# A change to a kernel

A Trainium2 kernel in Tile. Each change is traced through the code before it is run; then its result is given, and at the end why.

## The inputs

From the reference program:

~~~python
D_MODEL = 1024
BATCH = 1
SEQ = 512
DEPTH = 2
CHUNK = 64
Q_BLOCK = 128
D_MIX = D_MODEL
SSD_WIDTH = D_MIX // 2
SSD_HEAD_DIM = 64
SSD_HEADS = SSD_WIDTH // SSD_HEAD_DIM
SSD_GROUPS = 2
SSD_HPG = SSD_HEADS // SSD_GROUPS
SSD_STATE = 128
SSD_CONV = 4
SSD_CONV_DIM = SSD_WIDTH + 2 * SSD_GROUPS * SSD_STATE
SSD_IN = SSD_WIDTH + SSD_CONV_DIM + SSD_HEADS
FOX_WIDTH = D_MIX // 4
FOX_HEAD_DIM = 64
FOX_HEADS = FOX_WIDTH // FOX_HEAD_DIM
FOX_IN = 3 * FOX_WIDTH + FOX_HEADS
SCONV_WIDTH = D_MIX - SSD_WIDTH - FOX_WIDTH
SCONV_K = 3
SCONV_IN = 3 * SCONV_WIDTH
D_IN_PROJ = SSD_IN + FOX_IN + SCONV_IN
D_FF = 2816
ALPHA = (2 * DEPTH) ** 0.25
BETA = (8 * DEPTH) ** -0.25
LN_EPS = 1e-5
RMS_EPS = 1e-5
N_SUB = 3
kernel_name = "hybrid_ssd_fox_shortconv_macaron_deepnorm_adaln"
_first_inputs = setup_inputs
_narrow_inputs = setup_inputs
~~~

The reference program's inputs, by name, type and shape:

~~~text
x: float32 [1, 512, 1024]
c: float32 [1, 1024]
ln_in_g: float32 [1024]
ln_in_b: float32 [1024]
ada_w: float32 [2, 1024, 9216]
ada_b: float32 [2, 9216]
ffn1_w_in: float32 [2, 1024, 5632]
ffn1_w_out: float32 [2, 2816, 1024]
mix_w_in: float32 [2, 1024, 3084]
mix_w_out: float32 [2, 1024, 1024]
ssd_conv_w: float32 [2, 4, 1024]
ssd_conv_b: float32 [2, 1024]
ssd_dt_bias: float32 [2, 8]
ssd_a_log: float32 [2, 8]
ssd_d: float32 [2, 8]
ssd_norm_g: float32 [2, 512]
fox_f_bias: float32 [2, 4]
sconv_w: float32 [2, 3, 256]
ffn2_w_in: float32 [2, 1024, 5632]
ffn2_w_out: float32 [2, 2816, 1024]
ln_g: float32 [2, 3, 1024]
ln_b: float32 [2, 3, 1024]
~~~

## The kernel

This version passes the check below.

~~~python
from contextlib import ExitStack
import concourse.bass as bass
import concourse.tile as tile
from concourse import mybir
from concourse._compat import with_exitstack
from concourse.masks import make_identity
F32 = mybir.dt.float32
F32R = mybir.dt.float32r
BF16 = mybir.dt.bfloat16
AF = mybir.ActivationFunctionType
ALU = mybir.AluOpType
AX = mybir.AxisListType
P = 128
D = 1024
T = 512
NT = T // P
KD = D // P
DFF = 2816
NPAIR = DFF // 256
DEPTH = 2
ALPHA = (2 * DEPTH) ** 0.25
LN_EPS = 1e-5
RMS_EPS = 1e-5
NEG = -1.0e30
NLONG = 30
NTMP = 7
NW = 6
WSZ = 1072
C_Z, C_XS, C_B, C_C, C_DT = 0, 512, 1024, 1280, 1536
C_Q, C_K, C_V, C_F = 1544, 1800, 2056, 2312
C_SB, C_SC, C_SX = 2316, 2572, 2828
@with_exitstack
def trunk(ctx, tc, x, c, ln_in_g, ln_in_b, ada_w, ada_b, ffn1_w_in, ffn1_w_out,
          mix_w_in, mix_w_out, ssd_conv_w, ssd_conv_b, ssd_dt_bias, ssd_a_log,
          ssd_d, ssd_norm_g, fox_f_bias, sconv_w, ffn2_w_in, ffn2_w_out,
          ln_g, ln_b, out):
    nc = tc.nc
    pe, dve, act, pool, sp = nc.tensor, nc.vector, nc.scalar, nc.gpsimd, nc.sync
    const = ctx.enter_context(tc.tile_pool(name="const", bufs=1))
    rawp = ctx.enter_context(tc.tile_pool(name="rawp", bufs=2))
    adap = ctx.enter_context(tc.tile_pool(name="adap", bufs=2))
    whp = ctx.enter_context(tc.tile_pool(name="whp", bufs=NW))
    wlp = ctx.enter_context(tc.tile_pool(name="wlp", bufs=NW))
    lp = ctx.enter_context(tc.tile_pool(name="lp", bufs=NLONG))
    tp = ctx.enter_context(tc.tile_pool(name="tp", bufs=NTMP))
    hp = ctx.enter_context(tc.tile_pool(name="hp", bufs=1))
    sm = ctx.enter_context(tc.tile_pool(name="sm", bufs=4))
    psa = ctx.enter_context(tc.tile_pool(name="psa", bufs=4, space=bass.MemoryType.PSUM))
    psb = ctx.enter_context(tc.tile_pool(name="psb", bufs=4, space=bass.MemoryType.PSUM))
    def pa(shape, name):
        return psa.tile(shape, F32, tag="a", name=name)
    def pb(shape, name):
        return psb.tile(shape, F32, tag="b", name=name)
    def slot(shape, dt, name):
        return lp.tile(shape, dt, tag="s", name=name)
    def tmp(shape, name, dt=F32):
        return tp.tile(shape, dt, tag="t", name=name)
    def mm3(ps, lh, ll, rh, rl, first, last):
        pe.matmul(ps, ll, rh, start=first, stop=False)
        pe.matmul(ps, lh, rl, start=False, stop=False)
        pe.matmul(ps, lh, rh, start=False, stop=last)
    ident = const.tile([P, P], F32, name="ident")
    make_identity(nc, ident)
    identb = const.tile([P, P], BF16, name="identb")
    dve.tensor_copy(identb, ident)
    ones = const.tile([P, P], F32, name="ones")
    pool.memset(ones, 1.0)
    upper = const.tile([P, P], F32, name="upper")
    pool.affine_select(upper, ones, pattern=[[1, P]], compare_op=ALU.is_ge, fill=0.0,
                       base=0, channel_multiplier=-1)
    slowr = const.tile([P, P], F32R, name="slowr")
    slow = const.tile([P, P], F32, name="slow")
    pool.affine_select(slow, ones, pattern=[[-1, P]], compare_op=ALU.is_gt, fill=0.0,
                       base=0, channel_multiplier=1)
    dve.tensor_copy(slowr, slow)
    negm = tmp([P, P], "negm")
    pool.memset(negm, 0.0)
    negmb = const.tile([P, P], BF16, name="negmb")
    pool.affine_select(negm, negm, pattern=[[-1, P]], compare_op=ALU.is_ge, fill=NEG,
                       base=0, channel_multiplier=1)
    dve.tensor_copy(negmb, negm)
    selr = const.tile([4, 4, P], F32R, name="selr")
    dve.tensor_copy(selr, ident[0:4, 0:4].unsqueeze(2).to_broadcast([4, 4, P]))
    mhalf = const.tile([P, 2], F32, name="mhalf")
    pool.memset(mhalf, -0.5)
    sgn12 = const.tile([P, 12], F32, name="sgn12")
    pool.memset(sgn12[:, 0:4], -1.0)
    pool.memset(sgn12[:, 4:12], 1.0)
    cT = const.tile([P, KD], F32, name="cT")
    sp.dma_start(cT, c.rearrange("o (p k) -> p (o k)", k=KD))
    act.activation(cT, cT, AF.Silu)
    xt = [const.tile([P, D], F32, name=f"x{t}") for t in range(NT)]
    def load_x(t):
        sp.dma_start(xt[t], x[0, t * P:(t + 1) * P, :])
    R_CW, R_CB, R_SW, NROW = 72, 104, 112, 118
    vT = [const.tile([P, NROW], F32, name=f"vT{l}") for l in range(DEPTH)]
    lnT = const.tile([P, 112], F32, name="lnT")
    def rows_v(l):
        rows = slot([NROW, P], F32, f"rows{l}")
        act.dma_start(rows[0:72, :], ada_b[l].rearrange("(r p) -> r p", p=P))
        act.dma_start(rows[R_CW:R_CB, :], ssd_conv_w[l].rearrange("k (c p) -> (k c) p", p=P))
        act.dma_start(rows[R_CB:R_SW, :], ssd_conv_b[l].rearrange("(c p) -> c p", p=P))
        act.dma_start(rows[R_SW:NROW, :], sconv_w[l].rearrange("k (c p) -> (k c) p", p=P))
        ps = pb([P, NROW], f"pvt{l}")
        pe.transpose(ps, rows, ident[0:NROW, 0:NROW])
        dve.tensor_copy(vT[l], ps)
    def rows_ln():
        rows = slot([112, P], F32, "rowsl")
        act.dma_start(rows[0:8, :], ln_in_g.rearrange("(r p) -> r p", p=P))
        act.dma_start(rows[8:16, :], ln_in_b.rearrange("(r p) -> r p", p=P))
        act.dma_start(rows[16:64, :], ln_g.rearrange("l j (r p) -> (l j r) p", p=P))
        act.dma_start(rows[64:112, :], ln_b.rearrange("l j (r p) -> (l j r) p", p=P))
        ps = pb([P, 112], "plnt")
        pe.transpose(ps, rows, ident[0:112, 0:112])
        dve.tensor_copy(lnT, ps)
    bias12, na12, dbc = [], [], []
    def small_loads(l):
        b = const.tile([P, 12], F32, name=f"bias12{l}")
        act.dma_start(b[:, 0:4], fox_f_bias[l].partition_broadcast(P))
        act.dma_start(b[:, 4:12], ssd_dt_bias[l].partition_broadcast(P))
        bias12.append(b)
        na = const.tile([P, 12], F32, name=f"na12{l}")
        act.dma_start(na[:, 4:12], ssd_a_log[l].partition_broadcast(P))
        act.activation(na[:, 4:12], na[:, 4:12], AF.Exp)
        dve.tensor_scalar(na[:, 4:12], na[:, 4:12], -1.0, None, op0=ALU.mult)
        pool.memset(na[:, 0:4], -1.0)
        na12.append(na)
        d = const.tile([P, 8], F32, name=f"dbc{l}")
        act.dma_start(d, ssd_d[l].partition_broadcast(P))
        dbc.append(d)
    gates = {}
    aff = {}
    modA = [None] * 7
    modB = [None] * 7
    def ada_acc(l, col):
        w = ada_w[l].rearrange("(p k) f -> p k f", k=KD)
        acc = [slot([P, 512], F32, f"acc{l}_{col}_{h}") for h in range(2)]
        for k in range(KD):
            raw = adap.tile([P, D], F32, tag="ra", name=f"ra{l}_{col}_{k}")
            sp.dma_start(raw, w[:, k, col:col + D])
            for h in range(2):
                rk = raw[:, h * 512:(h + 1) * 512]
                if k == 0:
                    dve.tensor_scalar(acc[h], rk, cT[:, 0:1], None, op0=ALU.mult)
                else:
                    dve.scalar_tensor_tensor(acc[h], rk, cT[:, k:k + 1], acc[h],
                                             op0=ALU.mult, op1=ALU.add)
            yield acc
    def new_mod(s):
        modA[s] = const.tile([P, KD], F32, name=f"modA{s}")
        modB[s] = const.tile([P, KD], F32, name=f"modB{s}")
    def mod_finish(s, a, b, psc, pss):
        l, j = divmod(s, 3)
        g0, b0 = (0, 8) if s == 0 else (8 + 8 * s, 56 + 8 * s)
        r = j * 24
        sc, sh = modA[s][:, a:b], modB[s][:, a:b]
        mt = sm.tile([P, KD], F32, tag="mtmp", name="mtmp")[:, a:b]
        dve.scalar_tensor_tensor(sc, psc, 1.0, vT[l][:, r + 8 + a:r + 8 + b], op0=ALU.add, op1=ALU.add)
        dve.tensor_tensor(sh, pss, vT[l][:, r + a:r + b], ALU.add)
        dve.tensor_tensor(mt, sc, lnT[:, b0 + a:b0 + b], ALU.mult)
        dve.tensor_tensor(sh, sh, mt, ALU.add)
        dve.tensor_tensor(sc, sc, lnT[:, g0 + a:g0 + b], ALU.mult)
    def ada_ss(s):
        l, j = divmod(s, 3)
        new_mod(s)
        pres = []
        for which in (1, 0):
            acc = None
            for acc in ada_acc(l, (j * 3 + which) * D):
                yield
            ps = pb([P, KD], f"pm{s}_{which}")
            for k in range(KD):
                pe.matmul(ps[:, k:k + 1], acc[k // 4][:, (k % 4) * P:(k % 4 + 1) * P], ones[:, 0:1],
                          start=True, stop=True)
            if which == 1:
                sc = sm.tile([P, KD], F32, tag="sc", name="sc", bufs=2)
                dve.tensor_copy(sc, ps)
                ps = sc
            pres.append(ps)
        mod_finish(s, 0, KD, *pres)
    def ada_first(h):
        w = ada_w[0].rearrange("(p k) f -> p k f", k=KD)
        raws = []
        for which, pl, tag in ((1, whp, "wh"), (0, wlp, "wl")):
            c0 = which * D + h * 512
            if h == 0:
                for u in range(4):
                    raw = pl.tile([P, 2, 512], F32, tag=tag, name=f"rf{h}_{which}_{u}")
                    sp.dma_start(raw, w[:, 2 * u:2 * u + 2, c0:c0 + 512])
                    raws += [raw[:, 0, :], raw[:, 1, :]]
            else:
                for k in range(KD):
                    raw = slot([P, 512], F32, f"rf{h}_{which}_{k}")
                    sp.dma_start(raw, w[:, k, c0:c0 + 512])
                    raws.append(raw)
        return raws
    def ada_first_sum(h, raws):
        pres = []
        for which in (1, 0):
            r = raws[(1 - which) * KD:(2 - which) * KD]
            acc = tmp([P, 512], f"af{h}_{which}")
            dve.tensor_scalar(acc, r[0], cT[:, 0:1], None, op0=ALU.mult)
            for k in range(1, KD):
                dve.scalar_tensor_tensor(acc, r[k], cT[:, k:k + 1], acc, op0=ALU.mult, op1=ALU.add)
            ps = pb([P, 4], f"pmf{h}_{which}")
            for k in range(4):
                pe.matmul(ps[:, k:k + 1], acc[:, k * P:(k + 1) * P], ones[:, 0:1], start=True, stop=True)
            if which == 1:
                sc = sm.tile([P, KD], F32, tag="sc", name="sc", bufs=2)
                dve.tensor_copy(sc[:, 0:4], ps)
                ps = sc[:, 0:4]
            pres.append(ps)
        mod_finish(0, h * 4, h * 4 + 4, *pres)
    def ada_gate(s):
        l, j = divmod(s, 3)
        col = (j * 3 + 2) * D
        gate = [slot([P, 512], F32, f"gate{s}_{h}") for h in range(2)]
        for h in range(2):
            sp.dma_start(gate[h], ada_b[l, col + h * 512:col + h * 512 + 512].partition_broadcast(P))
        acc = None
        for acc in ada_acc(l, col):
            yield
        for h in range(2):
            ps = pb([P, 512], f"pg{s}_{h}")
            pe.matmul(ps, ones, acc[h], start=True, stop=True)
            dve.tensor_tensor(gate[h], ps, gate[h], ALU.add)
        gates[s] = gate
    def ln_vectors(s):
        g, b = (ln_in_g, ln_in_b) if s == 0 else (ln_g[(s - 1) // 3, (s - 1) % 3], ln_b[(s - 1) // 3, (s - 1) % 3])
        for n, v in (("g", g), ("b", b)):
            for h in range(2):
                a = slot([P, 512], F32, f"ln{n}{s}_{h}")
                act.dma_start(a, v[h * 512:(h + 1) * 512].partition_broadcast(P))
                aff[s, n, h] = a
    pending = []
    def tick(n=1):
        while pending and n:
            try:
                next(pending[0])
                n -= 1
            except StopIteration:
                pending.pop(0)
    def drain():
        while pending:
            tick()
    def load(w, c0, r0, k, n, name):
        raw = rawp.tile([P, 2048], F32, tag="raw", name="r" + name)
        v = raw[:, :k * n].rearrange("p (k f) -> p k f", f=n)
        sp.dma_start(v, w[r0:r0 + k * P, c0:c0 + n].rearrange("(k p) f -> p k f", p=P))
        return v
    def split(v, name):
        a, b = v.shape[1], v.shape[2]
        wh = whp.tile([P, WSZ], F32R, tag="wh", name="h" + name)[:, :a * b].rearrange("p (a b) -> p a b", b=b)
        wl = wlp.tile([P, WSZ], F32R, tag="wl", name="l" + name)[:, :a * b].rearrange("p (a b) -> p a b", b=b)
        act.activation(wh, v, AF.Copy)
        dve.tensor_tensor(wl, v, wh.bitcast(F32), ALU.subtract)
        return wh, wl
    def cols_unit(w, c0, name):
        v = load(w, c0, 0, KD, 256, name)
        return [split(v[:, :, j * P:(j + 1) * P], f"{name}_{j}") for j in range(2)]
    def rows_unit(w, r0, c0, nk, name):
        v = load(w, c0, r0, nk, 512, name)
        return [split(v[:, 2 * j:2 * j + 2, :], f"{name}_{j}") for j in range(nk // 2)]
    hT = [None, None]
    def new_hT(s):
        hT[0] = hp.tile([P, KD, T], F32R, tag="hh", name=f"hh{s}")
        hT[1] = hp.tile([P, KD, T], F32R, tag="hl", name=f"hl{s}")
    def ln_stat(t, h, st):
        dve.bn_stats(st[:, h, :], xt[t][:, h * 512:(h + 1) * 512])
    def new_st(t):
        return sm.tile([P, 2, 6], F32, tag=f"st{t}", name=f"st{t}", bufs=1)
    def ln_mr(st):
        mv = sm.tile([P, 2], F32, tag="mv", name="mv")
        dve.bn_aggr(mv, st)
        ve = sm.tile([P, 1], F32, tag="ve", name="ve")
        dve.tensor_scalar(ve, mv[:, 1:2], LN_EPS, None, op0=ALU.add)
        rs = sm.tile([P, 1], F32, tag="rs", name="rs")
        pool.tensor_tensor(rs, ve, mhalf[:, 0:1], ALU.pow)
        return mv[:, 0:1], rs
    def finish(t, st):
        mu, rs = ln_mr(st)
        for h in range(2):
            hs = slice(h * 512, (h + 1) * 512)
            xh = xt[t][:, hs]
            dve.scalar_tensor_tensor(xh, xh, mu, aff[6, "g", h], op0=ALU.subtract, op1=ALU.mult)
            dve.scalar_tensor_tensor(xh, xh, rs, aff[6, "b", h], op0=ALU.mult, op1=ALU.add)
            sp.dma_start(out[0, t * P:(t + 1) * P, hs], xh)
    def ln_norm(t, st):
        mu, rs = ln_mr(st)
        dve.tensor_scalar(xt[t], xt[t], mu, rs, op0=ALU.subtract, op1=ALU.mult)
    def modulate(s, t, qq=(0, 1)):
        ts = slice(t * P, (t + 1) * P)
        for q in qq:
            qs = slice(q * 4, q * 4 + 4)
            ps = pb([P, 4, P], f"ptr{s}_{t}_{q}")
            for k in range(4):
                kk = q * 4 + k
                pe.transpose(ps[:, k, :], xt[t][:, kk * P:(kk + 1) * P], ident)
            hf = tmp([P, 4, P], f"hf{s}_{t}_{q}")
            for k in range(4):
                kk = q * 4 + k
                act.activation(hf[:, k, :], ps[:, k, :], AF.Identity,
                               scale=modA[s][:, kk:kk + 1], bias=modB[s][:, kk:kk + 1])
            act.activation(hT[0][:, qs, ts], hf, AF.Copy)
            dve.tensor_tensor(hT[1][:, qs, ts], hf, hT[0][:, qs, ts].bitcast(F32), ALU.subtract)
    def x_affine(s, eng):
        ln_vectors(s)
        for t in range(NT):
            for h in range(2):
                xh = xt[t][:, h * 512:(h + 1) * 512]
                eng.tensor_tensor(xh, xh, aff[s, "g", h], ALU.mult)
                eng.tensor_tensor(xh, xh, aff[s, "b", h], ALU.add)
    def fold(s, ps, t, h, first, half):
        hs = slice(h * 512, (h + 1) * 512)
        gy = tmp([P, 512], "gy")
        if half:
            dve.scalar_tensor_tensor(gy, ps, 0.5, gates[s][h], op0=ALU.mult, op1=ALU.mult)
        else:
            dve.tensor_tensor(gy, ps, gates[s][h], ALU.mult)
        if first:
            dve.scalar_tensor_tensor(xt[t][:, hs], xt[t][:, hs], ALPHA, gy,
                                     op0=ALU.mult, op1=ALU.add)
        else:
            dve.tensor_tensor(xt[t][:, hs], xt[t][:, hs], gy, ALU.add)
    def by_token(ah, al):
        return lambda t: (ah[:, t * P:(t + 1) * P], al[:, t * P:(t + 1) * P])
    def ffn(s, w_in, w_out):
        for gi, grp in enumerate((range(0, 6), range(6, NPAIR))):
            acts = []
            for jp in grp:
                units, banks = [], []
                for which in range(2):
                    if s == 0 and jp == 0:
                        units.append(first_units[which])
                    else:
                        units.append(cols_unit(w_in, which * DFF + jp * 256, f"i{s}_{jp}_{which}"))
                    banks.append([pa([P, T], f"pf{s}_{jp}_{which}_{j}") for j in range(2)])
                    tick(2)
                for (ka, kb) in ((0, 4), (4, 8)) if s == 0 and jp == 0 else ((0, 8),):
                    for (a, b) in ((0, 256), (256, 512)) if jp == 0 and s > 0 else ((0, 512),):
                        for j in range(2):
                            for which in range(2):
                                wh, wl = units[which][j]
                                for k in range(ka, kb):
                                    mm3(banks[which][j][:, a:b], wh[:, k, :], wl[:, k, :],
                                        hT[0][:, k, a:b], hT[1][:, k, a:b], k == 0, k == KD - 1)
                for j in range(2):
                    sg = tmp([P, T], "sg")
                    act.activation(sg, banks[0][j], AF.Silu)
                    af = tmp([P, T], "af")
                    dve.tensor_tensor(af, sg, banks[1][j], ALU.mult)
                    ah = slot([P, T], F32R, f"ah{s}_{jp}_{j}")
                    al = slot([P, T], F32R, f"al{s}_{jp}_{j}")
                    act.activation(ah, af, AF.Copy)
                    dve.tensor_tensor(al, af, ah.bitcast(F32), ALU.subtract)
                    acts.append(by_token(ah, al))
                if jp == 1:
                    x_affine(s, pool)
                    if s == 0:
                        rows_v(1)
                        small_loads(0)
                        small_loads(1)
            last = gi == 1
            if last:
                drain()
                if s == 5:
                    ln_vectors(6)
            out_proj(s, w_out, grp[0] * 256, acts, True, not last, last)
    def out_proj(s, w_out, r0, acts, half, first, last):
        n = len(acts)
        st = [new_st(t) for t in range(NT)] if last else None
        if last and s < 5:
            new_hT(s + 1)
        for h in range(2):
            ws = []
            for a in range(0, n, 4):
                for wh, wl in rows_unit(w_out, r0 + a * P, h * 512, min(4, n - a), f"o{s}_{r0}_{h}_{a}"):
                    ws += [(wh[:, k, :], wl[:, k, :]) for k in range(2)]
            banks = [(pa, pb)[h]([P, 512], f"po{s}_{r0}_{h}_{t}") for t in range(NT)]
            def go(ks, t):
                for k in ks:
                    mm3(banks[t], *acts[k](t), *ws[k], k == 0, k == n - 1)
            nhead = n if not (last and h == 1) else max(0, n - 10)
            for k in range(nhead):
                for t in range(NT):
                    go((k,), t)
            for t in range(NT):
                go(range(nhead, n), t)
                fold(s, banks[t], t, h, first, half)
                if last:
                    ln_stat(t, h, st[t])
                if last and h == 1:
                    if s == 5:
                        finish(t, st[t])
                        continue
                    ln_norm(t, st[t])
                    if t > 0:
                        modulate(s + 1, t - 1)
            if last and h == 1 and s < 5:
                modulate(s + 1, NT - 1)
    def mixer(s, l):
        w_in, w_out = mix_w_in[l], mix_w_out[l]
        def feat(c0, name, epi, halves=False):
            us = cols_unit(w_in, c0, name)
            banks = [pa([P, T], f"pj{name}_{j}") for j in range(2)]
            for (a, b) in (((0, 256), (256, 512)) if halves else ((0, 512),)):
                for j in range(2):
                    wh, wl = us[j]
                    for k in range(KD):
                        mm3(banks[j][:, a:b], wh[:, k, :], wl[:, k, :],
                            hT[0][:, k, a:b], hT[1][:, k, a:b], k == 0, k == KD - 1)
            for j in range(2):
                epi(j, banks[j])
        v_l = vT[l]
        def conv_silu(ci, dst):
            def epi(j, ps):
                cc = ci + j
                w = lambda k: v_l[:, R_CW + k * 8 + cc:R_CW + k * 8 + cc + 1]
                acc = slot([P, T], F32, f"cv{s}_{cc}")
                act.activation(acc, ps, AF.Identity, scale=w(3), bias=v_l[:, R_CB + cc:R_CB + cc + 1])
                for sh in (1, 2, 3):
                    dve.scalar_tensor_tensor(acc[:, sh:], ps[:, :T - sh], w(3 - sh), acc[:, sh:],
                                             op0=ALU.mult, op1=ALU.add)
                silus.append(act.activation(acc, acc, AF.Silu))
                dst[cc] = acc
            return epi
        xbc = {}
        silus = []
        v0 = sm.tile([P, NT, 12], F32, tag="v0", name="v0", bufs=1)
        us = []
        for u in range(2):
            raw = rawp.tile([P, 2048], F32, tag="raw", name=f"rm{s}v{u}")
            v = raw[:, 0:4 * 268].rearrange("p (k f) -> p k f", f=268)
            rs = slice(u * 512, (u + 1) * 512)
            sp.dma_start(v[:, :, 0:260], w_in[rs, C_V:C_V + 260].rearrange("(k p) f -> p k f", p=P))
            sp.dma_start(v[:, :, 260:268], w_in[rs, C_DT:C_DT + 8].rearrange("(k p) f -> p k f", p=P))
            us.append(split(v, f"m{s}v{u}"))
        vv = []
        for t in range(NT):
            ts = slice(t * P, (t + 1) * P)
            ps = pa([P, 268], f"pv{s}_{t}")
            for k in range(KD):
                wh, wl = us[k // 4]
                mm3(ps, hT[0][:, k, ts], hT[1][:, k, ts], wh[:, k % 4, :], wl[:, k % 4, :],
                    k == 0, k == KD - 1)
            dve.tensor_tensor(v0[:, t, :], ps[:, 256:268], bias12[l], ALU.add)
            if t % 2 == 0:
                vv.append(slot([P, 2, 256], F32, f"v{s}_{t}"))
            act.activation(vv[-1][:, t % 2, :], ps[:, 0:256], AF.Copy)
        feat(C_B, f"m{s}b", conv_silu(4, xbc), halves=True)
        feat(C_C, f"m{s}c", conv_silu(6, xbc), halves=True)
        x_affine(s, pool)
        feat(C_XS, f"m{s}x0", conv_silu(0, xbc))
        feat(C_XS + 256, f"m{s}x1", conv_silu(2, xbc))
        btok = []
        for tt in range(2):
            ps = pb([P, 2, 2, P], f"pbt{s}_{tt}")
            for t in range(2):
                for g in range(2):
                    o = (2 * tt + t) * P
                    pe.transpose(ps[:, t, g, :], xbc[4 + g][:, o:o + P], ident)
            b = slot([P, 2, 2, P], F32, f"btok{s}_{tt}")
            act.activation(b, ps, AF.Copy)
            btok.append(b)
        def s48(name):
            return sm.tile([P, NT, 12], F32, tag=name, name=name, bufs=1)
        def b48(v):
            return v[:, None, :].to_broadcast([P, NT, 12])
        av, ee, zz, z2, pp_, dt = (s48(n) for n in ("av", "ee", "zz", "z2", "ppl", "dt"))
        dve.tensor_tensor(v0, v0, b48(sgn12), ALU.mult)
        dve.scalar_tensor_tensor(av, v0, -1.0, v0, op0=ALU.mult, op1=ALU.max)
        ei = act.activation(ee, av, AF.Exp, scale=-1.0)
        for si in silus:
            tc.add_manual_dep(ei.ins, si.ins.name,
                              mybir.DependencyInfo(mybir.DependencyClass.NoSync, mybir.DependencyReason.DATA),
                              reason="one activation table at a time")
        dve.tensor_scalar(av, ee, 2.0, None, op0=ALU.add)
        dve.reciprocal(av, av)
        dve.tensor_tensor(zz, ee, av, ALU.mult)
        dve.tensor_tensor(z2, zz, zz, ALU.mult)
        dve.tensor_scalar(pp_, z2, 1.0 / 17, None, op0=ALU.mult)
        for m in (15, 13, 11, 9, 7, 5, 3):
            dve.scalar_tensor_tensor(pp_, pp_, 1.0 / m, z2, op0=ALU.add, op1=ALU.mult)
        dve.scalar_tensor_tensor(pp_, pp_, 1.0, zz, op0=ALU.add, op1=ALU.mult)
        dve.tensor_scalar(v0, v0, 0.0, None, op0=ALU.max)
        dve.scalar_tensor_tensor(dt, pp_, 2.0, v0, op0=ALU.mult, op1=ALU.add)
        a12 = s48("a12")
        dve.tensor_tensor(a12, dt, b48(na12[l]), ALU.mult)
        dt8 = dt[:, :, 4:12]
        ah, al = s48("a12h"), s48("a12l")
        dve.tensor_copy(ah.bitcast(F32R), a12)
        dve.tensor_tensor(al.bitcast(F32R), a12, ah, ALU.subtract)
        psc = pb([P, 3, NT, 8], f"pcs{s}")
        for i, m in enumerate((upper, ones, slow)):
            pe.matmul(psc[:, i], m, a12[:, :, 4:12], start=True, stop=True)
        edec = sm.tile([P, 3, NT, 8], F32, tag="edec", name="edec", bufs=1)
        act.activation(edec, psc, AF.Exp)
        psf = pb([P, NT, 4], f"pcf{s}")
        pe.matmul(psf, upper, a12[:, :, 0:4], start=True, stop=False)
        for j in range(1, NT):
            pe.matmul(psf[:, j:, :], ones, a12[:, 0:NT - j, 0:4], start=False, stop=j == NT - 1)
        cf = sm.tile([P, NT, 4], F32, tag="cf", name="cf", bufs=1)
        dve.tensor_copy(cf, psf)
        psr = pb([4, T], f"pcr{s}")
        for t in range(NT):
            pe.transpose(psr[:, t * P:(t + 1) * P], cf[:, t, :], ident)
        ncf = tmp([4, T], "ncf")
        dve.tensor_scalar(ncf, psr, -1.0, None, op0=ALU.mult)
        nch = slot([4, T], F32R, "nch")
        ncl = slot([4, T], F32R, "ncl")
        dve.tensor_copy(nch, ncf)
        dve.tensor_tensor(ncl, ncf, nch.bitcast(F32), ALU.subtract)
        xdt, xd = [], []
        for t in range(NT):
            ts = slice(t * P, (t + 1) * P)
            ps = pb([P, 8, 64], f"pxt{s}_{t}")
            for cc in range(4):
                pe.transpose(ps[:, 2 * cc:2 * cc + 2, :], xbc[cc][:, ts], ident)
            if t % 2 == 0:
                xp = adap.tile([P, 2, 8, 64], F32, tag="ra", name=f"xdt{s}_{t}")
            a = xp[:, t % 2]
            b = slot([P, 8, 64], F32, f"xd{s}_{t}")
            dve.tensor_tensor(a, ps, dt8[:, t, :].unsqueeze(2).to_broadcast([P, 8, 64]), ALU.mult)
            dve.tensor_tensor(b, ps, dbc[l].unsqueeze(2).to_broadcast([P, 8, 64]), ALU.mult)
            xdt.append(a)
            xd.append(b)
        zs = []
        def z_proj():
            ws = []
            for u in range(2):
                for wh, wl in rows_unit(w_in, u * 512, C_Z, 4, f"m{s}z{u}"):
                    ws += [(wh[:, k, :], wl[:, k, :]) for k in range(2)]
            banks = [pa([P, 512], f"pz{s}_{t}") for t in range(NT)]
            for t in range(NT):
                ts = slice(t * P, (t + 1) * P)
                for k in range(KD):
                    mm3(banks[t], hT[0][:, k, ts], hT[1][:, k, ts], *ws[k], k == 0, k == KD - 1)
            for t in range(NT):
                z = slot([P, 512], F32, f"zs{s}_{t}")
                act.activation(z, banks[t], AF.Tanh, scale=0.5)
                dve.scalar_tensor_tensor(z, z, 1.0, banks[t], op0=ALU.add, op1=ALU.mult)
                zs.append(z)
        state = []
        yT = []
        ngb_t = slot([P, 512], F32, f"ngb{s}")
        sp.dma_start(ngb_t, ssd_norm_g[l].partition_broadcast(P))
        ms = [None] * NT
        def ssd_decay(i):
            ts = slice(i * P, (i + 1) * P)
            pcb = pb([P, 2, P], f"pbc{s}_{i}")
            for g in range(2):
                pe.matmul(pcb[:, g, :], xbc[4 + g][:, ts], xbc[6 + g][:, ts], start=True, stop=True)
            cbm = tmp([P, 2, P], "cbm")
            dve.tensor_tensor(cbm, pcb, upper[:, None, :].to_broadcast([P, 2, P]), ALU.mult)
            ms[i] = []
            for g in range(2):
                pd = pb([P, 4, P], f"pd{s}_{i}_{g}")
                for n, src in enumerate((ah, al)):
                    am = tmp([P, 4, P], f"am{s}_{i}_{g}_{n}", F32R)
                    pool.tensor_tensor(am, src[:, i, 4 + 4 * g:8 + 4 * g].unsqueeze(2).to_broadcast([P, 4, P]),
                                       upper[:, None, :].to_broadcast([P, 4, P]), ALU.mult)
                    pe.matmul(pd, slowr, am, start=n == 0, stop=n == 1)
                m = tmp([P, 4, P], f"m{s}_{i}_{g}")
                act.activation(m, pd, AF.Exp)
                dve.tensor_tensor(m, m, cbm[:, g:g + 1, :].to_broadcast([P, 4, P]), ALU.mult)
                ms[i].append(m)
        def ssd_state(i):
            xw = tmp([P, 8, 64], f"xw{s}_{i}")
            dve.tensor_tensor(xw, xdt[i], edec[:, 2, i, :].unsqueeze(2).to_broadcast([P, 8, 64]), ALU.mult)
            pss = pb([P, 8, 64], f"pss{s}_{i}")
            for g in range(2):
                pe.matmul(pss[:, 4 * g:4 * g + 4, :], btok[i // 2][:, i % 2, g, :],
                          xw[:, 4 * g:4 * g + 4, :], start=True, stop=True)
            snew = slot([P, 8, 64], F32, f"st{s}_{i}")
            if i == 0:
                act.activation(snew, pss, AF.Copy)
            else:
                dve.tensor_tensor(snew, state[i - 1], edec[:, 1, i, :].unsqueeze(2).to_broadcast([P, 8, 64]),
                                  ALU.mult)
                dve.tensor_tensor(snew, snew, pss, ALU.add)
            state.append(snew)
        def ssd_y(i):
            ts = slice(i * P, (i + 1) * P)
            psy = pb([P, 8, 64], f"py{s}_{i}")
            for h in range(8):
                pe.matmul(psy[:, h, :], ms[i][h // 4][:, h % 4, :], xdt[i][:, h, :], start=True, stop=True)
            dve.tensor_tensor(xd[i], xd[i], psy, ALU.add)
            if i > 0:
                pso = pb([P, 8, 64], f"pyo{s}_{i}")
                for g in range(2):
                    pe.matmul(pso[:, 4 * g:4 * g + 4, :], xbc[6 + g][:, ts],
                              state[i - 1][:, 4 * g:4 * g + 4, :], start=True, stop=True)
                yo = tmp([P, 8, 64], f"yo{s}_{i}")
                dve.tensor_tensor(yo, pso, edec[:, 0, i, :].unsqueeze(2).to_broadcast([P, 8, 64]), ALU.mult)
                dve.tensor_tensor(xd[i], xd[i], yo, ALU.add)
        def ssd_out(i):
            y = xd[i].rearrange("p h d -> p (h d)")
            dve.tensor_tensor(y, y, zs[i], ALU.mult)
            ss = sm.tile([P, 2], F32, tag="ss", name="ss")
            sq = tmp([P, 512], "sq")
            for g in range(2):
                act.activation(sq[:, g * 256:(g + 1) * 256], y[:, g * 256:(g + 1) * 256], AF.Square,
                               scale=0.5, accum_out=ss[:, g:g + 1])
            dve.tensor_scalar(ss, ss, 1.0 / 256, RMS_EPS, op0=ALU.mult, op1=ALU.add)
            rs = sm.tile([P, 2], F32, tag="rs2", name="rs2")
            pool.tensor_tensor(rs, ss, mhalf, ALU.pow)
            for g in range(2):
                gs = slice(g * 256, (g + 1) * 256)
                dve.scalar_tensor_tensor(y[:, gs], y[:, gs], rs[:, g:g + 1], ngb_t[:, gs],
                                         op0=ALU.mult, op1=ALU.mult)
            ps = pb([P, 4, P], f"pyt{s}_{i}")
            for cc in range(4):
                pe.transpose(ps[:, cc, :], y[:, cc * P:(cc + 1) * P], ident)
            yf = tmp([P, 4, P], "yf")
            act.activation(yf, ps, AF.Copy, scale=0.5)
            yh = slot([P, 4, P], F32R, f"yh{s}_{i}")
            yl = slot([P, 4, P], F32R, f"yl{s}_{i}")
            act.activation(yh, yf, AF.Copy)
            dve.tensor_tensor(yl, yf, yh.bitcast(F32), ALU.subtract)
            yT.append((yh, yl))
        qT, kT = [], []
        def q_epi(j, ps):
            q = slot([P, T], F32, f"q{s}_{j}")
            act.activation(q, ps, AF.Copy, scale=0.125)
            qT.append(q)
        def k_epi(j, ps):
            k = slot([P, T], F32, f"k{s}_{j}")
            act.activation(k, ps, AF.Copy)
            kT.append(k)
        fT = []
        def attn(i):
            n = (i + 1) * P
            pso = pb([P, 2, P], f"pfo{s}_{i}")
            probs = [None] * 4
            def scores(h):
                pr, o = h // 2, (h % 2) * 64
                ps = pb([P, T], f"pS{s}_{i}_{h}")
                pe.matmul(ps[:, :n], qT[pr][o:o + 64, i * P:(i + 1) * P], kT[pr][o:o + 64, :n],
                          start=True, stop=False)
                pe.matmul(ps[:, :n], selr[:, h, :], nch[:, :n], start=False, stop=False)
                pe.matmul(ps[:, :n], selr[:, h, :], ncl[:, :n], start=False, stop=False)
                pe.matmul(ps[:, i * P:n], identb, negmb, start=False, stop=True)
                mx = sm.tile([P, 1], F32, tag="mx", name="mx")
                dve.reduce_max(mx, ps[:, :n], axis=AX.X)
                dve.tensor_scalar(mx, mx, -1.0, None, op0=ALU.mult)
                prob = tmp([P, T], "prob")
                sum_ = sm.tile([P, 1], F32, tag="sme", name="sme")
                act.activation(prob[:, :n], ps[:, :n], AF.Exp, bias=mx, accum_out=sum_)
                dve.reciprocal(sum_, sum_)
                dve.tensor_scalar(prob[:, :n], prob[:, :n], sum_, None, op0=ALU.mult)
                probs[h] = prob
            def values(h):
                pr, o = h // 2, (h % 2) * 64
                ps = pb([P, NT, P], f"pPT{s}_{i}_{h}")
                for j in range(i + 1):
                    pe.transpose(ps[:, j, :], probs[h][:, j * P:(j + 1) * P], ident)
                ptt = tmp([P, NT, P], "ptt")
                act.activation(ptt[:, :i + 1, :], ps[:, :i + 1, :], AF.Copy)
                for j in range(i + 1):
                    pe.matmul(pso[o:o + 64, pr, :], vv[j // 2][:, j % 2, h * 64:(h + 1) * 64],
                              ptt[:, j, :], start=j == 0, stop=j == i)
            scores(0)
            for h in range(4):
                if h < 3:
                    scores(h + 1)
                values(h)
            fhl = slot([P, 2, 2, P], F32R, f"fhl{s}_{i}")
            fh, fl = fhl[:, 0], fhl[:, 1]
            act.activation(fh, pso, AF.Copy)
            dve.tensor_tensor(fl, pso, fh.bitcast(F32), ALU.subtract)
            fT.append((fh, fl))
        cS, uS, gT = [], [], []
        def c_epi(j, ps):
            t_ = slot([P, T], F32, f"sc{s}_{j}")
            act.activation(t_, ps, AF.Copy)
            cS.append(t_)
        def x_epi(j, ps):
            u = cS[j]
            dve.tensor_tensor(u, ps, u, ALU.mult)
            w = lambda k: v_l[:, R_SW + 2 * k + j:R_SW + 2 * k + j + 1]
            a = slot([P, T], F32, f"su{s}_{j}")
            dve.tensor_scalar(a, u, w(2), None, op0=ALU.mult)
            for sh in (1, 2):
                dve.scalar_tensor_tensor(a[:, sh:], u[:, :T - sh], w(2 - sh), a[:, sh:],
                                         op0=ALU.mult, op1=ALU.add)
            uS.append(a)
        def b_epi(j, ps):
            a = uS[j]
            dve.tensor_tensor(a, ps, a, ALU.mult)
            gh = slot([P, T], F32R, f"gh{s}_{j}")
            gl = slot([P, T], F32R, f"gl{s}_{j}")
            act.activation(gh, a, AF.Copy)
            dve.tensor_tensor(gl, a, gh.bitcast(F32), ALU.subtract)
            gT.append((gh, gl))
        feat(C_Q, f"m{s}q", q_epi)
        ssd_decay(0)
        ssd_decay(1)
        ssd_state(0)
        ssd_y(0)
        feat(C_K, f"m{s}k", k_epi)
        ssd_decay(2)
        ssd_state(1)
        ssd_y(1)
        z_proj()
        ssd_decay(3)
        ssd_state(2)
        ssd_y(2)
        ssd_y(3)
        attn(0)
        ssd_out(0)
        feat(C_SC, f"m{s}sc", c_epi)
        attn(1)
        ssd_out(1)
        feat(C_SX, f"m{s}sx", x_epi)
        attn(2)
        ssd_out(2)
        feat(C_SB, f"m{s}sb", b_epi)
        attn(3)
        ssd_out(3)
        acts = [(lambda t, k=k: (yT[t][0][:, k, :], yT[t][1][:, k, :])) for k in range(4)]
        acts += [(lambda t, k=k: (fT[t][0][:, k, :], fT[t][1][:, k, :])) for k in range(2)]
        acts += [by_token(*g) for g in gT]
        out_proj(s, w_out, 0, acts, False, True, True)
    st0 = [new_st(t) for t in range(NT)]
    def ln_in(t):
        for h in range(2):
            ln_stat(t, h, st0[t])
        ln_norm(t, st0[t])
    new_mod(0)
    new_hT(0)
    rows_v(0)
    rows_ln()
    for t in range(NT):
        load_x(t)
    raws0 = ada_first(0)
    first_units = [cols_unit(ffn1_w_in[0], which * DFF, f"i0_0_{which}") for which in range(2)]
    raws1 = ada_first(1)
    for t in range(NT):
        ln_in(t)
    ada_first_sum(0, raws0)
    for t in range(NT):
        modulate(0, t, (0,))
    ada_first_sum(1, raws1)
    for t in range(NT):
        modulate(0, t, (1,))
    for s in range(6):
        l, j = divmod(s, 3)
        if j == 0:
            pending += [ada_gate(s), ada_ss(s + 1), ada_gate(s + 1), ada_ss(s + 2)]
            ffn(s, ffn1_w_in[l], ffn1_w_out[l])
        elif j == 1:
            mixer(s, l)
        else:
            pending += [ada_gate(s)] + ([ada_ss(s + 1)] if s < 5 else [])
            ffn(s, ffn2_w_in[l], ffn2_w_out[l])
_INS = ['x', 'c', 'ln_in_g', 'ln_in_b', 'ada_w', 'ada_b', 'ffn1_w_in', 'ffn1_w_out',
        'mix_w_in', 'mix_w_out', 'ssd_conv_w', 'ssd_conv_b', 'ssd_dt_bias', 'ssd_a_log',
        'ssd_d', 'ssd_norm_g', 'fox_f_bias', 'sconv_w', 'ffn2_w_in', 'ffn2_w_out',
        'ln_g', 'ln_b']
_OUTS = [((1, 512, 1024), 'float32')]
def kernel(**inputs):
    import numpy as _np
    import concourse.bacc as _bacc
    import concourse.tile as _tile
    from concourse import mybir as _mybir
    from concourse.bass_utils import run_bass_kernel_spmd as _run
    nc = _bacc.Bacc("TRN2", target_bir_lowering=False, num_devices=1)
    arrays, args = {}, []
    for name in _INS:
        a = _np.ascontiguousarray(inputs[name])
        arrays[f"in_{name}_dram"] = a
        args.append(nc.dram_tensor(f"in_{name}_dram", a.shape, _mybir.dt.from_np(a.dtype), kind="ExternalInput").ap())
    for i, (shape, dtype) in enumerate(_OUTS):
        dt = _mybir.dt.from_np(_np.dtype(dtype))
        args.append(nc.dram_tensor(f"out_{i}_dram", shape, dt, kind="ExternalOutput").ap())
    with _tile.TileContext(nc) as tc:
        trunk(tc, *args)
    r = _run(nc, [arrays], core_ids=[0])
    got = tuple(r.results[0][f"out_{i}_dram"] for i in range(len(_OUTS)))
    return got[0]
~~~

## The check

Each version is built for the chip and then run in the instruction-level simulator with its race detector on. The run must end, and the outputs must be finite and agree with the reference within bounds. A version can fail by a data race, a semaphore race, a deadlock, NaN or inf, wrong values, a read of memory that it has not written, or a refusal by the build. The simulator fills memory that was never written with NaN and refuses most reads of bytes that still belong to an earlier tile. Tile gives a tile its slot at its first write; tiles of one tag take their slots in the order in which the code first writes them, while other ready work may be reordered; a deadlock over slots is found when the kernel is built. The race detector takes semaphore waits and drains, with what follows from them, as order. Queue order serves between TensorE's matmuls and transposes, except in the row-tile case below; on another engine it does not order a compute instruction's write after an earlier compute instruction's read, whatever the distance. It also counts as data races, when nothing orders them, two engines on one PSUM bank and 32-partition quadrant, reads included; two matmuls from different row tiles of one tiling mode into one bank and quadrant; and two Pool instructions in which different Q7 cores both read or both write the same 16 partitions, the cores being counted from each operand's start partition. A wait on an engine's compute instruction covers its earlier compute instructions. Most reads of SBUF or PSUM bytes last written under another tensor's name are refused, padding included.

## Change 1, to the kernel above

~~~diff
--- before.py
+++ after.py
@@ -25,6 +25,7 @@
 NLONG = 30
 NTMP = 7
 NW = 6
+LAG = 3
 WSZ = 1072
 C_Z, C_XS, C_B, C_C, C_DT = 0, 512, 1024, 1280, 1536
 C_Q, C_K, C_V, C_F = 1544, 1800, 2056, 2312
@@ -44,7 +45,7 @@
     lp = ctx.enter_context(tc.tile_pool(name="lp", bufs=NLONG))
     tp = ctx.enter_context(tc.tile_pool(name="tp", bufs=NTMP))
     hp = ctx.enter_context(tc.tile_pool(name="hp", bufs=1))
-    sm = ctx.enter_context(tc.tile_pool(name="sm", bufs=4))
+    sm = ctx.enter_context(tc.tile_pool(name="sm", bufs=3))
     psa = ctx.enter_context(tc.tile_pool(name="psa", bufs=4, space=bass.MemoryType.PSUM))
     psb = ctx.enter_context(tc.tile_pool(name="psb", bufs=4, space=bass.MemoryType.PSUM))
     def pa(shape, name):
@@ -65,6 +66,8 @@
     dve.tensor_copy(identb, ident)
     ones = const.tile([P, P], F32, name="ones")
     pool.memset(ones, 1.0)
+    onesr = const.tile([P, P], F32R, name="onesr")
+    dve.tensor_copy(onesr, ones)
     upper = const.tile([P, P], F32, name="upper")
     pool.affine_select(upper, ones, pattern=[[1, P]], compare_op=ALU.is_ge, fill=0.0,
                        base=0, channel_multiplier=-1)
@@ -75,12 +78,14 @@
     dve.tensor_copy(slowr, slow)
     negm = tmp([P, P], "negm")
     pool.memset(negm, 0.0)
+    selr = const.tile([100, 4, P], F32R, name="selr")
+    dve.tensor_copy(selr, negm[0:100, 0:4].unsqueeze(2).to_broadcast([100, 4, P]))
+    for o in (0, 32, 64, 96):
+        dve.tensor_copy(selr[o:o + 4], ident[o:o + 4, o:o + 4].unsqueeze(2).to_broadcast([4, 4, P]))
     negmb = const.tile([P, P], BF16, name="negmb")
     pool.affine_select(negm, negm, pattern=[[-1, P]], compare_op=ALU.is_ge, fill=NEG,
                        base=0, channel_multiplier=1)
     dve.tensor_copy(negmb, negm)
-    selr = const.tile([4, 4, P], F32R, name="selr")
-    dve.tensor_copy(selr, ident[0:4, 0:4].unsqueeze(2).to_broadcast([4, 4, P]))
     mhalf = const.tile([P, 2], F32, name="mhalf")
     pool.memset(mhalf, -0.5)
     sgn12 = const.tile([P, 12], F32, name="sgn12")
@@ -101,6 +106,8 @@
         act.dma_start(rows[R_CW:R_CB, :], ssd_conv_w[l].rearrange("k (c p) -> (k c) p", p=P))
         act.dma_start(rows[R_CB:R_SW, :], ssd_conv_b[l].rearrange("(c p) -> c p", p=P))
         act.dma_start(rows[R_SW:NROW, :], sconv_w[l].rearrange("k (c p) -> (k c) p", p=P))
+        return rows
+    def rows_vt(l, rows):
         ps = pb([P, NROW], f"pvt{l}")
         pe.transpose(ps, rows, ident[0:NROW, 0:NROW])
         dve.tensor_copy(vT[l], ps)
@@ -145,6 +152,8 @@
                 else:
                     dve.scalar_tensor_tensor(acc[h], rk, cT[:, k:k + 1], acc[h],
                                              op0=ALU.mult, op1=ALU.add)
+            yield acc
+        for _ in range(LAG):
             yield acc
     def new_mod(s):
         modA[s] = const.tile([P, KD], F32, name=f"modA{s}")
@@ -199,12 +208,16 @@
         for which in (1, 0):
             r = raws[(1 - which) * KD:(2 - which) * KD]
             acc = tmp([P, 512], f"af{h}_{which}")
-            dve.tensor_scalar(acc, r[0], cT[:, 0:1], None, op0=ALU.mult)
-            for k in range(1, KD):
+            k0 = 4 if h == 0 else 0
+            dve.tensor_scalar(acc, r[k0], cT[:, k0:k0 + 1], None, op0=ALU.mult)
+            for k in range(k0 + 1, KD):
                 dve.scalar_tensor_tensor(acc, r[k], cT[:, k:k + 1], acc, op0=ALU.mult, op1=ALU.add)
             ps = pb([P, 4], f"pmf{h}_{which}")
-            for k in range(4):
-                pe.matmul(ps[:, k:k + 1], acc[:, k * P:(k + 1) * P], ones[:, 0:1], start=True, stop=True)
+            for j in range(4):
+                js = slice(j * P, (j + 1) * P)
+                for k in range(k0):
+                    pe.matmul(ps[:, j:j + 1], r[k][:, js], cT[:, k:k + 1], start=k == 0, stop=False)
+                pe.matmul(ps[:, j:j + 1], acc[:, js], ones[:, 0:1], start=k0 == 0, stop=True)
             if which == 1:
                 sc = sm.tile([P, KD], F32, tag="sc", name="sc", bufs=2)
                 dve.tensor_copy(sc[:, 0:4], ps)
@@ -221,8 +234,12 @@
         for acc in ada_acc(l, col):
             yield
         for h in range(2):
+            hi, lo = tmp([P, 512], "gh", F32R), tmp([P, 512], "gl", F32R)
+            act.activation(hi, acc[h], AF.Copy)
+            dve.tensor_tensor(lo, acc[h], hi.bitcast(F32), ALU.subtract)
             ps = pb([P, 512], f"pg{s}_{h}")
-            pe.matmul(ps, ones, acc[h], start=True, stop=True)
+            pe.matmul(ps, onesr, hi, start=True, stop=False)
+            pe.matmul(ps, onesr, lo, start=False, stop=True)
             dve.tensor_tensor(gate[h], ps, gate[h], ALU.add)
         gates[s] = gate
     def ln_vectors(s):
@@ -233,16 +250,25 @@
                 act.dma_start(a, v[h * 512:(h + 1) * 512].partition_broadcast(P))
                 aff[s, n, h] = a
     pending = []
-    def tick(n=1):
-        while pending and n:
+    credit = [0.0, 0.0]
+    def begin(*gens):
+        pending.extend(gens)
+        credit[0] = 0.0
+        credit[1] = len(pending) and 2.6 if len(gens) > 2 else 1.5
+    def tick():
+        credit[0] += credit[1]
+        while pending and credit[0] >= 1:
             try:
                 next(pending[0])
-                n -= 1
+                credit[0] -= 1
             except StopIteration:
                 pending.pop(0)
     def drain():
         while pending:
-            tick()
+            try:
+                next(pending[0])
+            except StopIteration:
+                pending.pop(0)
     def load(w, c0, r0, k, n, name):
         raw = rawp.tile([P, 2048], F32, tag="raw", name="r" + name)
         v = raw[:, :k * n].rearrange("p (k f) -> p k f", f=n)
@@ -303,6 +329,15 @@
                                scale=modA[s][:, kk:kk + 1], bias=modB[s][:, kk:kk + 1])
             act.activation(hT[0][:, qs, ts], hf, AF.Copy)
             dve.tensor_tensor(hT[1][:, qs, ts], hf, hT[0][:, qs, ts].bitcast(F32), ALU.subtract)
+    def modulate_all(q):
+        for kk in range(4 * q, 4 * q + 4):
+            ps = pb([P, T], f"ptr0_{kk}")
+            for t in range(NT):
+                pe.transpose(ps[:, t * P:(t + 1) * P], xt[t][:, kk * P:(kk + 1) * P], ident)
+            hf = tmp([P, T], f"hf0_{kk}")
+            act.activation(hf, ps, AF.Identity, scale=modA[0][:, kk:kk + 1], bias=modB[0][:, kk:kk + 1])
+            act.activation(hT[0][:, kk, :], hf, AF.Copy)
+            dve.tensor_tensor(hT[1][:, kk, :], hf, hT[0][:, kk, :].bitcast(F32), ALU.subtract)
     def x_affine(s, eng):
         ln_vectors(s)
         for t in range(NT):
@@ -335,15 +370,18 @@
                     else:
                         units.append(cols_unit(w_in, which * DFF + jp * 256, f"i{s}_{jp}_{which}"))
                     banks.append([pa([P, T], f"pf{s}_{jp}_{which}_{j}") for j in range(2)])
-                    tick(2)
-                for (ka, kb) in ((0, 4), (4, 8)) if s == 0 and jp == 0 else ((0, 8),):
-                    for (a, b) in ((0, 256), (256, 512)) if jp == 0 and s > 0 else ((0, 512),):
-                        for j in range(2):
-                            for which in range(2):
-                                wh, wl = units[which][j]
-                                for k in range(ka, kb):
-                                    mm3(banks[which][j][:, a:b], wh[:, k, :], wl[:, k, :],
-                                        hT[0][:, k, a:b], hT[1][:, k, a:b], k == 0, k == KD - 1)
+                    tick()
+                if s == 0 and jp == 0:
+                    order = [(k, k + 1, 0, T, j, which) for k in range(KD) for which in range(2) for j in range(2)]
+                elif jp == 0:
+                    order = [(0, KD, a, a + 256, j, which) for a in (0, 256) for which in range(2) for j in range(2)]
+                else:
+                    order = [(0, KD, 0, T, j, which) for j in range(2) for which in range(2)]
+                for (ka, kb, a, b, j, which) in order:
+                    wh, wl = units[which][j]
+                    for k in range(ka, kb):
+                        mm3(banks[which][j][:, a:b], wh[:, k, :], wl[:, k, :],
+                            hT[0][:, k, a:b], hT[1][:, k, a:b], k == 0, k == KD - 1)
                 for j in range(2):
                     sg = tmp([P, T], "sg")
                     act.activation(sg, banks[0][j], AF.Silu)
@@ -357,12 +395,13 @@
                 if jp == 1:
                     x_affine(s, pool)
                     if s == 0:
-                        rows_v(1)
+                        rows1 = rows_v(1)
                         small_loads(0)
                         small_loads(1)
+                if s == 0 and jp == 3:
+                    rows_vt(1, rows1)
             last = gi == 1
             if last:
-                drain()
                 if s == 5:
                     ln_vectors(6)
             out_proj(s, w_out, grp[0] * 256, acts, True, not last, last)
@@ -376,6 +415,7 @@
             for a in range(0, n, 4):
                 for wh, wl in rows_unit(w_out, r0 + a * P, h * 512, min(4, n - a), f"o{s}_{r0}_{h}_{a}"):
                     ws += [(wh[:, k, :], wl[:, k, :]) for k in range(2)]
+                tick()
             banks = [(pa, pb)[h]([P, 512], f"po{s}_{r0}_{h}_{t}") for t in range(NT)]
             def go(ks, t):
                 for k in ks:
@@ -394,6 +434,8 @@
                         finish(t, st[t])
                         continue
                     ln_norm(t, st[t])
+                    if t == 0:
+                        drain()
                     if t > 0:
                         modulate(s + 1, t - 1)
             if last and h == 1 and s < 5:
@@ -499,17 +541,17 @@
         pe.matmul(psf, upper, a12[:, :, 0:4], start=True, stop=False)
         for j in range(1, NT):
             pe.matmul(psf[:, j:, :], ones, a12[:, 0:NT - j, 0:4], start=False, stop=j == NT - 1)
-        cf = sm.tile([P, NT, 4], F32, tag="cf", name="cf", bufs=1)
-        dve.tensor_copy(cf, psf)
-        psr = pb([4, T], f"pcr{s}")
+        cf = tmp([P, NT, 100], "cf")
+        pool.memset(cf, 0.0)
+        for o in (0, 32, 64, 96):
+            dve.tensor_scalar(cf[:, :, o:o + 4], psf, -1.0, None, op0=ALU.mult)
+        psr = pb([100, T], f"pcr{s}")
         for t in range(NT):
             pe.transpose(psr[:, t * P:(t + 1) * P], cf[:, t, :], ident)
-        ncf = tmp([4, T], "ncf")
-        dve.tensor_scalar(ncf, psr, -1.0, None, op0=ALU.mult)
-        nch = slot([4, T], F32R, "nch")
-        ncl = slot([4, T], F32R, "ncl")
-        dve.tensor_copy(nch, ncf)
-        dve.tensor_tensor(ncl, ncf, nch.bitcast(F32), ALU.subtract)
+        ncf = slot([100, T], F32R, "ncf")
+        dve.tensor_copy(ncf, psr)
+        for o in (32, 96):
+            dve.tensor_tensor(ncf[o:o + 4], psr[o:o + 4], ncf[o:o + 4].bitcast(F32), ALU.subtract)
         xdt, xd = [], []
         for t in range(NT):
             ts = slice(t * P, (t + 1) * P)
@@ -637,8 +679,7 @@
                 ps = pb([P, T], f"pS{s}_{i}_{h}")
                 pe.matmul(ps[:, :n], qT[pr][o:o + 64, i * P:(i + 1) * P], kT[pr][o:o + 64, :n],
                           start=True, stop=False)
-                pe.matmul(ps[:, :n], selr[:, h, :], nch[:, :n], start=False, stop=False)
-                pe.matmul(ps[:, :n], selr[:, h, :], ncl[:, :n], start=False, stop=False)
+                pe.matmul(ps[:, :n], selr[o:o + 36, h, :], ncf[o:o + 36, :n], start=False, stop=False)
                 pe.matmul(ps[:, i * P:n], identb, negmb, start=False, stop=True)
                 mx = sm.tile([P, 1], F32, tag="mx", name="mx")
                 dve.reduce_max(mx, ps[:, :n], axis=AX.X)
@@ -728,7 +769,7 @@
         ln_norm(t, st0[t])
     new_mod(0)
     new_hT(0)
-    rows_v(0)
+    rows_vt(0, rows_v(0))
     rows_ln()
     for t in range(NT):
         load_x(t)
@@ -738,20 +779,18 @@
     for t in range(NT):
         ln_in(t)
     ada_first_sum(0, raws0)
-    for t in range(NT):
-        modulate(0, t, (0,))
+    modulate_all(0)
     ada_first_sum(1, raws1)
-    for t in range(NT):
-        modulate(0, t, (1,))
+    modulate_all(1)
     for s in range(6):
         l, j = divmod(s, 3)
         if j == 0:
-            pending += [ada_gate(s), ada_ss(s + 1), ada_gate(s + 1), ada_ss(s + 2)]
+            begin(ada_gate(s), ada_ss(s + 1), ada_gate(s + 1), ada_ss(s + 2))
             ffn(s, ffn1_w_in[l], ffn1_w_out[l])
         elif j == 1:
             mixer(s, l)
         else:
-            pending += [ada_gate(s)] + ([ada_ss(s + 1)] if s < 5 else [])
+            begin(ada_gate(s), *([ada_ss(s + 1)] if s < 5 else []))
             ffn(s, ffn2_w_in[l], ffn2_w_out[l])
 _INS = ['x', 'c', 'ln_in_g', 'ln_in_b', 'ada_w', 'ada_b', 'ffn1_w_in', 'ffn1_w_out',
         'mix_w_in', 'mix_w_out', 'ssd_conv_w', 'ssd_conv_b', 'ssd_dt_bias', 'ssd_a_log',
~~~

### Trace

1. Hunks in order.
- `LAG = 3`; `sm` bufs 4→3.
- `onesr` [128,128] F32R; `selr` becomes [100,4,128], zeroed from `negm`, identity blocks at rows 0, 32, 64, 96.
- `rows_vt` split off; `rows1` (tag s) lives from jp 1 to jp 3.
- `ada_acc` yields 11 times.
- `ada_first_sum`, h=0: k 0..3 summed on TensorE into `pmf`.
- `ada_gate`: `hi`/`lo` (tag t), two F32R matmuls.
- `begin`/`tick` credit.
- `modulate_all`: one tag b bank per kk.
- `ffn`: new matmul order, `drain` removed.
- `out_proj`: `tick` per weight unit, `drain` at t=0.
- `cf` [128,4,100] in tag t, `psr` [100,512], one `ncf` slot.
- `scores`: one K=36 matmul.
- Driver calls.

2. Are the generators finished before their results are used? `credit[1]` parses as `(len(pending) and 2.6) if len(gens) > 2 else 1.5`. Ticks per `ffn`: 1-12 in group one, 13-18 in the first `out_proj` (n=12, three units per h), 19-28 in group two, 29-34 in the last `out_proj`.
- s=0, 3: yields are 11+22+11+22=66. The gate ends at tick 5 (credit 13.0), long before the first `fold`. All four end at tick 26 (67.6).
- s=2: 33 yields at 1.5 end at tick 23 (34.5); `gates[2]` is set at tick 8.
- s=5: the gate alone, tick 8.
So the `drain()` at t=0 finds `pending` empty. It therefore asks for no tag b bank while the four `po` banks of h=1 are held. `modA[s+1]` exists before `modulate(s + 1, t - 1)`.

3. Does tag s (30 slots) deadlock? The peak is in the first `out_proj` of s=0 or 3, with 24 `ah`/`al` tiles live until the h=1 matmuls.
- Tick 12 (31.2): gate(s) 2, the second `acc` pair of `ada_ss` 2. Total 28.
- Tick 14 (36.4): `ada_ss` finishes and `ada_gate(s+1)` writes 2 gate tiles, total 30. Its `acc` pair needs the old pair. That pair is released by the `pm` matmuls, which need only a tag b bank, and h=0 uses `pa`. Total stays 30.
- Tick 18 (46.8): the gate finishes; `hi`, `lo` read `acc`, which frees it for `ada_ss(s+2)`. The `pg` tiles are written before the h=1 `banks` and released by `dve.tensor_tensor(gate[h], ps, gate[h], ALU.add)`. Again 30.
`rows1` and the four `aff` tiles are gone by jp 3. Group two holds 20+2+2+2=26; s=2 holds 24+2+2=28; s=5 holds 20+2+4. The mixer uses one slot fewer. The count touches 30 and never needs a 31st.

4. SBUF bytes per partition, tiles padded to 32. Pools: rawp 16384, adap 8192, whp+wlp 51456, lp 61440, tp 14336, hp 32768, sum 184576. `const` before: xt 16384, five 512-byte tiles 2560, identb+negmb 512, selr 2048, mhalf/sgn12/cT 128, vT 960, lnT 448, small loads 320, mod 384, sum 23744. `sm` before: eight default tags ×4×32 = 1024, sc 64, st 256, v0 192, nine s48 tiles 1728, edec 384, cf 64, sum 3712. Old total 212032. The change adds 512 (`onesr`) and removes 256 and 64: 212224. The Trainium skill, "SBUF — State Buffer", gives about 208 KiB usable. About 600 bytes remain. `cf` at 1600 bytes fits the 2048-byte tag t slot.

5. `sm` at three slots: `mx` and `sme` die inside `scores`, `mv`/`rs` inside `ln_norm` or `finish`, `mtmp` inside `mod_finish`. No tag holds a tile across the creation of three more.

6. `ada_first_sum`, h=0. Column j=0: `start=k == 0` at k=0, k=1..3 accumulate, then `acc` (k 4..7) against `ones[:, 0:1]` with `start=False`. Column 1 then starts. The Trainium skill, "PSUM — Partial Sum Buffer", says a start clears the written-bits of the bank and leaves the data, so finished column 0 keeps its sum; the groups never interleave. `r[k][:, js].T @ cT[:, k]` contracts over p, and both `w` and `cT` use `(p k)`. For h=1, `k0=0` gives the old single matmul. Two of the four raws in each of the tags wh/wl are now released by TensorE. The third and fourth splits of `first_units` wait for raws of their tags, but these matmuls and the DVE sums depend only on the raws, `cT`, `acc` and a bank, so no cycle forms.

7. `selr`, `cf`, `ncf`: is every byte read also written, and is the sum right?
- `selr` takes `negm[0:100, 0:4]` after `pool.memset(negm, 0.0)` and before the `affine_select`; Tile tracks that write-after-read. All 100 rows are written, then rows o..o+3 hold the identity.
- `pool.memset(cf, 0.0)` covers `cf`, which is SBUF; columns o..o+3 receive −`psf`.
- Each transpose takes [128,100] to `psr[0:100, 128 columns]`; t=0..3 fill all 512 columns, one bank.
- `dve.tensor_copy(ncf, psr)` writes 100 rows rounded. Rows 32:36 and 96:100 then become `psr` minus the rounded value, with one PSUM input and one SBUF input on the same partitions.
- h=0: o=0, rows 0..35 select row 0 (high) plus row 32 (low); rows 4..31 are zero times zero. h=1: o=64, rows 64..99 select rows 65 and 97. h=3: rows 67 and 99, the last within 100.
The result equals the old `nch + ncl`, sign included.

8. Row tiles in `pS`. The q·k matmul has K=64 at partition o; the new one has K=36 at the same o, so both operands start on the same row position. The mask matmul has K=128 from partition 0, another tiling mode. Heads with different `o` write different `pS` tiles, hence different banks while both are live. Queue order between TensorE instructions serves here. Whether a float32r operand at row 64 is restricted, the Trainium skill does not say; its "TensorE: Matmul & The Clock Gate" allows starts at 0/32/64/96 matching both operands, which holds.

9. `ada_gate`: `onesr`, `hi`, `lo` are all F32R, written by engine ops under their own names, fully, before the matmuls. The group starts once and stops once in one bank of 512 columns. Ones are exact, so the sum is `hi + lo`.

10. `modulate_all`: kk=0..3, then 4..7; four transposes fill [128,512] in token order, and `modA[0][:, kk]` is written by `mod_finish(0, h*4, h*4+4)` just before. All of `hT[:, kk, :]` is written.

11. `ffn` orders. s=0, jp=0: k outermost over four separate `pa` banks, each with `first` at k=0 and `last` at k=7. jp=0, s>0: the half at a=0 completes all eight k before a=256 starts in that bank. `vT[1]` is written at jp 3 of s=0 and first read by `ada_ss(3)` during s=2.

12. No fault was found. The riskiest new access is `selr[o:o + 36, h, :]` with `ncf[o:o + 36, :n]`, closed by the full writes `dve.tensor_copy(ncf, psr)` and `pool.memset(cf, 0.0)` and by the shared start o. The remaining risks are the exact 30-slot peak (deadlock at build) and the SBUF margin of about 600 bytes or the float32r operand at row 64 (refusal). The forecast is that the version passes.

Verdict before the run: it passes the check (chance of passing: 77 in 100).

### Result

The version passed the check.

## Why change 1 passed

A near version failed with a data race:

~~~text
PsumBankConflict: PSUM bank conflict (core 0): PE WRITE(pS1_0_1_4191) and the earlier PE WRITE(pS1_0_1_4191) both use PSUM bank 5, partitions 0-31, and nothing orders them: the earlier instruction is PE instruction #2440 and engine PE is only synchronized with PE instructions through #2425. PSUM collision: two Tensor Engine matmuls from different row tiles (stationary operands at SBUF partitions 64 and 0, tiling mode 64x128) write the same PSUM bank quadrant (partitions 0-127 and 0-127) without ordering. The PE array runs different row tiles of one tiling mode concurrently; on trn2 this is NRT error 1004 (PSUM_COLLISION) at 4 or more fp32 columns per matmul and silently wrong sums at 1-2 col [cut]
~~~

From that version to this one (the hunks that bear on the fault; 2 others are left out):

~~~diff
--- before.py
+++ after.py
@@ -79,14 +79,12 @@
     negm = tmp([P, P], "negm")
     pool.memset(negm, 0.0)
+    selr = const.tile([100, 4, P], F32R, name="selr")
+    dve.tensor_copy(selr, negm[0:100, 0:4].unsqueeze(2).to_broadcast([100, 4, P]))
+    for o in (0, 32, 64, 96):
+        dve.tensor_copy(selr[o:o + 4], ident[o:o + 4, o:o + 4].unsqueeze(2).to_broadcast([4, 4, P]))
     negmb = const.tile([P, P], BF16, name="negmb")
     pool.affine_select(negm, negm, pattern=[[-1, P]], compare_op=ALU.is_ge, fill=NEG,
                        base=0, channel_multiplier=1)
     dve.tensor_copy(negmb, negm)
-    selr = const.tile([36, 4, P], F32R, name="selr")
-    dve.tensor_copy(selr, ident[0:36, 4:8].unsqueeze(2).to_broadcast([36, 4, P]))
-    for o in (0, 32):
-        dve.tensor_copy(selr[o:o + 4], ident[o:o + 4, o:o + 4].unsqueeze(2).to_broadcast([4, 4, P]))
-    cf36 = const.tile([P, NT, 36], F32, name="cf36")
-    pool.memset(cf36, 0.0)
     mhalf = const.tile([P, 2], F32, name="mhalf")
     pool.memset(mhalf, -0.5)
@@ -543,12 +542,15 @@
         for j in range(1, NT):
             pe.matmul(psf[:, j:, :], ones, a12[:, 0:NT - j, 0:4], start=False, stop=j == NT - 1)
-        for o in (0, 32):
-            dve.tensor_scalar(cf36[:, :, o:o + 4], psf, -1.0, None, op0=ALU.mult)
-        psr = pb([36, T], f"pcr{s}")
+        cf = tmp([P, NT, 100], "cf")
+        pool.memset(cf, 0.0)
+        for o in (0, 32, 64, 96):
+            dve.tensor_scalar(cf[:, :, o:o + 4], psf, -1.0, None, op0=ALU.mult)
+        psr = pb([100, T], f"pcr{s}")
         for t in range(NT):
-            pe.transpose(psr[:, t * P:(t + 1) * P], cf36[:, t, :], ident)
-        ncf = slot([36, T], F32R, "ncf")
+            pe.transpose(psr[:, t * P:(t + 1) * P], cf[:, t, :], ident)
+        ncf = slot([100, T], F32R, "ncf")
         dve.tensor_copy(ncf, psr)
-        dve.tensor_tensor(ncf[32:36], psr[32:36], ncf[32:36].bitcast(F32), ALU.subtract)
+        for o in (32, 96):
+            dve.tensor_tensor(ncf[o:o + 4], psr[o:o + 4], ncf[o:o + 4].bitcast(F32), ALU.subtract)
         xdt, xd = [], []
         for t in range(NT):
@@ -678,5 +680,5 @@
                 pe.matmul(ps[:, :n], qT[pr][o:o + 64, i * P:(i + 1) * P], kT[pr][o:o + 64, :n],
                           start=True, stop=False)
-                pe.matmul(ps[:, :n], selr[:, h, :], ncf[:, :n], start=False, stop=False)
+                pe.matmul(ps[:, :n], selr[o:o + 36, h, :], ncf[o:o + 36, :n], start=False, stop=False)
                 pe.matmul(ps[:, i * P:n], identb, negmb, start=False, stop=True)
                 mx = sm.tile([P, 1], F32, tag="mx", name="mx")
~~~

The exposed place is the new matmul in `scores`. It accumulates into the `pS` bank right after the q·k matmul, whose operands start at partition `o`, 0 or 64. The message gives the rule: matmuls from different row tiles must not write one bank and quadrant unordered. The message limits this to row tiles of one tiling mode.

The near version read `selr[:, h, :], ncf[:, :n]`, 36 rows from partition 0. `pS1_0_1` is s=1, i=0, h=1, so `o` is 64. That gives the message's "partitions 64 and 0, tiling mode 64x128": q·k at 64, the K=36 matmul at 0, both into bank 5.

This version reads `selr[o:o + 36, h, :], ncf[o:o + 36, :n]`, so both matmuls use one row tile and queue order serves. The 100-row `selr` and `ncf` supply copies at rows 64 and 96; `ncf` gets them from the 100 columns of `cf` through the transposes. Head 1 picks rows 65 and 97, and every row is written first.

The original kernel also read `selr` at partition 0 for odd heads, but with K=4, likely a different tiling mode from 64x128. The K=128 mask matmul is likely covered the same way. Chip behaviour of this version: not run.

The trace in hindsight. The forecast was right. Step 8 decided it: the K=64 and K=36 matmuls share the start `o`, which is the condition the near version broke. Step 7 closed the reads. One slip is in step 6: the matmuls "depend only on the raws, `cT`, `acc` and a bank". They also read `ones[:, 0:1]`, which is written at kernel start, so no cycle follows. The tick counts, the 30-slot peak and the 212224 bytes recount correctly. Step 4 assumed 32-byte padding and nothing allocated by the unprinted `make_identity`. The pass settles the slot peak, the SBUF fit and the float32r operand at row 64 for the build and simulator, not for the chip.

To carry over. When a change alters K or the start partition of a matmul that accumulates into a PSUM bank another matmul also writes, check for every head offset whether the two now share a tiling mode. If they do and share a quadrant, their operands must start at the same partition, unless a wait or an explicit drain orders the two.
